# A change to a kernel

A Trainium2 kernel in Tile for eight cores. Each change is traced through the code before it is run; then its result is given, and at the end why.

## The inputs

From the reference program:

~~~python
D_MODEL = 1024
BATCH = 1
SEQ = 1024
DEPTH = 1
N_META = 16
GRID_W = 64
EPS = 1e-6
MLA_HEADS = 8
MLA_NOPE = 128
MLA_ROPE = 64
MLA_V = 128
MLA_Q_RANK = 256
MLA_KV_RANK = 256
MLA_WIDTH = MLA_HEADS * MLA_V
ROPE_BASE = 10000.0
Q_BLOCK = 128
NA_HEADS = 16
NA_HEAD_DIM = 64
NA_WIDTH = NA_HEADS * NA_HEAD_DIM
NA_WIN_R = 8
NA_WIN_C = 16
D_INNER = MLA_WIDTH + NA_WIDTH
IN_SIZES = (MLA_Q_RANK, MLA_KV_RANK, MLA_ROPE, MLA_WIDTH, NA_WIDTH, NA_WIDTH, NA_WIDTH, NA_WIDTH)
D_IN_PROJ = sum(IN_SIZES)
kernel_name = "hybrid_mla_neighbourhood_attention_encoder_layer"
_drawn_inputs = setup_float32
def setup_float32(seed: int = 0) -> dict:
    key = jax.random.key(0)
    ks = jax.random.split(key, 20)
    f32 = jnp.float32
    def nrm(k, shape, scale):
        return jax.random.normal(k, shape, f32) * scale
    def gain(k, shape):
        return 1.0 + 0.05 * jax.random.normal(k, shape, f32)
    return {
        "x": jax.random.normal(ks[0], (BATCH, SEQ, D_MODEL), f32),
        "meta_tokens": nrm(ks[1], (N_META, D_MODEL), 1.0),
        "norm_w": gain(ks[2], (DEPTH, D_MODEL)),
        "w_in": nrm(ks[3], (DEPTH, D_MODEL, D_IN_PROJ), D_MODEL ** -0.5),
        "q_lat_norm_w": gain(ks[4], (DEPTH, MLA_Q_RANK)),
        "kv_lat_norm_w": gain(ks[5], (DEPTH, MLA_KV_RANK)),
        "w_uq": nrm(ks[6], (DEPTH, MLA_Q_RANK, MLA_HEADS * (MLA_NOPE + MLA_ROPE)), MLA_Q_RANK ** -0.5),
        "w_ukv": nrm(ks[7], (DEPTH, MLA_KV_RANK, MLA_HEADS * (MLA_NOPE + MLA_V)), MLA_KV_RANK ** -0.5),
        "mla_qn_w": gain(ks[8], (DEPTH, MLA_NOPE)),
        "mla_qpe_w": gain(ks[9], (DEPTH, MLA_ROPE)),
        "mla_kn_w": gain(ks[10], (DEPTH, MLA_NOPE)),
        "mla_kpe_w": gain(ks[11], (DEPTH, MLA_ROPE)),
        "na_q_norm_w": gain(ks[12], (DEPTH, NA_HEAD_DIM)),
        "na_k_norm_w": gain(ks[13], (DEPTH, NA_HEAD_DIM)),
        "na_rel_bias": nrm(ks[14], (DEPTH, NA_HEADS, 2 * NA_WIN_R - 1, 2 * NA_WIN_C - 1), 0.5),
        "na_meta_bias": nrm(ks[15], (DEPTH, NA_HEADS, N_META), 0.5),
        "w_out": nrm(ks[16], (DEPTH, D_INNER, D_MODEL), D_INNER ** -0.5),
    }
def setup_float32(seed=0):
    import zlib
    import numpy as np
    out = dict(_drawn_inputs(seed))
    spreads = {}
    factors = {'norm_w': 7.907,
     'q_lat_norm_w': 8.0,
     'kv_lat_norm_w': 8.0,
     'mla_qn_w': 8.0,
     'mla_qpe_w': 8.0,
     'mla_kn_w': 8.0,
     'mla_kpe_w': 8.0,
     'na_q_norm_w': 8.0,
     'na_k_norm_w': 8.0,
     'na_meta_bias': 5.907}
    for name, (base, spread) in spreads.items():
        noise = np.random.default_rng([zlib.crc32(name.encode()), seed]).standard_normal(out[name].shape)
        drawn = base * np.exp(spread * noise) if base else spread * noise
        out[name] = jnp.asarray(drawn.astype(out[name].dtype))
    for name, factor in factors.items():
        out[name] = (out[name] * factor).astype(out[name].dtype)
    return out
def setup_inputs():
    return {k: jnp.asarray(v).astype(jnp.bfloat16) for k, v in setup_float32(0).items()}
~~~

## The kernel

This version passes the check below. Parts that the changes do not touch are left out, as marked.

~~~python
import numpy as np
import ml_dtypes
import concourse.bass as bass
from concourse import mybir
from concourse import replica_groups as RG
from contextlib import ExitStack
ALU = mybir.AluOpType
AF = mybir.ActivationFunctionType
AX = mybir.AxisListType
BF = mybir.dt.bfloat16
FH = mybir.dt.float16
F32 = mybir.dt.float32
EPS = 1e-6
ALL = [list(range(8))]
# ... lines 15 to 23 left out
def _tables():
# ... lines 25 to 29 left out
    ident = np.eye(128)
# ... lines 31 to 42 left out
    rope_m = np.zeros((128, 128), np.float32)
    rope_m[0:16] = rope[0:16]
    const = np.concatenate([b(ident), ident.astype(np.float16).view(ml_dtypes.bfloat16), b(mask), b(anti_p),
                            rope_m.view(ml_dtypes.bfloat16)], 1)
    return rope, np.ascontiguousarray(const).view(np.float32)
def kernel(tc, ins, outs):
    nc = tc.nc
    w_in, w_out = ins["w_in"], ins["w_out"]
    out = outs[0]
    rope_np, const_np = _tables()
    rope_d = nc.inline_tensor(rope_np, name="rope_tab")
    const_d = nc.inline_tensor(const_np, name="const_tab")
    sdma, gdma, adma = nc.sync.dma_start, nc.gpsimd.dma_start, nc.scalar.dma_start
    pid_s = nc.sync.partition_id()
    def bcast(src, n):
        return bass.AP(tensor=src.tensor, offset=src.offset, ap=[[0, 128], [1, n]])
    def row(src):
        return src.rearrange("(a b) -> a b", a=1)
# ... lines 61 to 66 stand in the diff
        def T(shape, dt, name):
            return cp.tile(shape, dt, name=name)
        def S(shape=(128, 512)):
            return sp_.tile(list(shape), F32, name="s")
        def O(shape):
            return op_.tile(list(shape), F32, name="o")
        def TP(dt):
            return tpp.tile([128, 8, 128], dt, name="tp")
        def after(first, then):
            tc.add_manual_dep(then.ins, first.ins.name,
                              mybir.DependencyInfo(mybir.DependencyClass.Sync, mybir.DependencyReason.DATA))
        E = mybir.EngineType
        manual = tc.manual_schedule(engines={E.PE, E.DVE, E.Activation, E.Pool, E.SP})
        manual.__enter__()
        x_own = T([128, 1024], BF, "x_own")
        sdma(out=x_own[:], in_=ins["x"][0])
        const_f = T([128, 384], F32, "const")
        adma(out=const_f[:], in_=const_d[:])
        const = const_f[:].bitcast(BF)
        ident = const[:, 0:128]
        identh = const[:, 128:256].bitcast(FH)
        mask = const[:, 256:320]
        anti = const[0:64, 320:512]
        rope_m = const[0:16, 512:768].bitcast(F32).unsqueeze(1)
        nw8 = T([8, 128], BF, "nw8")
        sdma(out=nw8[:], in_=ins["norm_w"][0].rearrange("(k p) -> k p", p=128))
        wl = T([128, 8, 576], BF, "wl")
        w_v = w_in[0].rearrange("(k p) c -> p k c", p=128)
        sdma(out=wl[:, 0:4, :], in_=w_v[:, 0:4, 0:576])
        vst = T([8, 128], BF, "vst")
        rst = T([30, 64], BF, "rst")
        nc.vector.memset(rst[:], 0.0)
        rel_v = ins["na_rel_bias"][0].rearrange("h r c -> (h r) c")
# ... lines 100 to 102 left out
        sdma(out=vst[0:2, :], in_=ins["q_lat_norm_w"][0].rearrange("(k p) -> k p", p=128))
        sdma(out=vst[2:4, :], in_=ins["kv_lat_norm_w"][0].rearrange("(k p) -> k p", p=128))
        rope_own = T([128, 1, 128], F32, "rope_own")
        sdma(out=rope_own[:, 0, :], in_=rope_d[bass.ds(pid_s * 128 + 16, 128), :])
        xm = T([16, 1024], BF, "xm")
        adma(out=xm[:], in_=ins["meta_tokens"][:])
        mb = T([128, 2, 16], BF, "mb")
        sdma(out=mb[:].rearrange("p a b -> p (a b)"), in_=bcast(ins["na_meta_bias"][0].rearrange("a b -> (a b)"), 32))
        wn = T([128, 8, 640], BF, "wn")
        offs = [1600, 2624, 3648, 576, 4672]
        for g in range(3):
            sdma(out=wn[:, :, g * 128:(g + 1) * 128], in_=w_v[:, :, bass.ds(pid_s * 128 + offs[g], 128)])
        wuq = T([128, 2, 192], BF, "wuq")
        wukv = T([128, 2, 256], BF, "wukv")
        rope_q = T([128, 8, 128], F32, "rope_q")
        late0 = [sdma(out=wuq[:], in_=ins["w_uq"][0].rearrange("(k p) c -> p k c", p=128)),
                 sdma(out=wukv[:], in_=ins["w_ukv"][0].rearrange("(k p) c -> p k c", p=128))]
        late1 = []
        for g in range(3, 5):
            late1.append(sdma(out=wn[:, :, g * 128:(g + 1) * 128], in_=w_v[:, :, bass.ds(pid_s * 128 + offs[g], 128)]))
        late1.append(sdma(out=rope_q[:], in_=rope_d[16:1040, :].rearrange("(t p) c -> p t c", p=128)))
        wo = T([128, 16, 1024], BF, "wo")
        wo_v = w_out[0].rearrange("(k p) c -> p k c", p=128)
        late2 = []
        for k in (0, 4, 8, 12):
            late2.append(sdma(out=wo[:, k:k + 4, :], in_=wo_v[:, k:k + 4, :]))
        gdma(out=vst[4:5, :], in_=row(ins["mla_qn_w"][0]))
        gdma(out=vst[5:6, :], in_=row(ins["mla_kn_w"][0]))
        for i, nm_ in ((6, "na_q_norm_w"), (7, "na_k_norm_w")):
            w_ = ins[nm_][0]
            gdma(out=vst[i:i + 1, :].rearrange("a (b c) -> a b c", b=2),
                 in_=bass.AP(tensor=w_.tensor, offset=w_.offset, ap=[[64, 1], [0, 2], [1, 64]]))
        pew = T([128, 2, 64], BF, "pew")
        gdma(out=pew[:, 1, :], in_=bcast(ins["mla_kpe_w"][0], 64))
        gdma(out=pew[:, 0, :], in_=bcast(ins["mla_qpe_w"][0], 64))
        mhalf = T([128, 16], F32, "mhalf")
        nc.vector.memset(mhalf[:], -0.5)
        NP = 4
        PNI = [T([128, 640], BF, f"pni{i}") for i in range(NP)]
        PNE = [T([128, 640], BF, f"pne{i}") for i in range(NP)]
        PM = [T([128, 1152], BF, f"pm{i}") for i in range(2)]
        Vm = T([128, 9, 129], BF, "Vm")
        qpe = T([128, 8, 128], FH, "qpe")
        rrel = T([64, 2, 16], BF, "rrel")
        lw = T([128, 5], F32, "lw")
        kTz = T([128, 2, 1040], FH, "kTz")
        Vna = T([128, 8, 2, 65], BF, "Vna")
        Vx = T([128, 5, 2, 65], BF, "Vx")
        gs = T([128, 8, 256], F32, "gs")
        qkn = T([128, 9, 256], FH, "qkn")
        jkn = [T([128, 4, 65], F32, f"jkn{i}") for i in range(2)]
        jkm = [T([128, 3, 129], F32, f"jkm{i}") for i in range(2)]
# ... lines 155 to 176 left out
        def eps_pow(dst, src, n, p=128):
# ... lines 178 to 180 left out
        sndh = T([128, 8, 128], FH, "sndh")
        hT = T([128, 8, 8, 128], FH, "hT")
        hm = T([128, 8, 16], FH, "hm")
# ... lines 184 to 210 left out
        h_ = h_norm(x_own[:], 128, ssq)
# ... lines 212 to 214 left out
        every = T([128, 8, 5, 128], FH, "every")
        msn = T([128, 5, 16], FH, "msn")
        with tc.collective(replica_groups=ALL, shared_outs=[hT[:], every[:]], sems=2) as cc:
            inc = cc.remote_dma_broadcast_einops(hT[:], sndh[:], remote_sem=cc.sems[0], repeat="R p a f -> S p R a f")
            cc.wait_inc(cc.sems[0], inc, acquire=[hT[:]])
# ... lines 220 to 224 left out
            wq2 = T([128, 2], F32, "wq2")
            nc.vector.tensor_scalar(wq2[:, 0:1], vec[:, 4:5], vec[:, 5:6], 128 * 192 ** -0.5, ALU.mult, ALU.mult)
            nc.vector.tensor_scalar(wq2[:, 1:2], vec[:, 6:7], vec[:, 7:8], 8.0, ALU.mult, ALU.mult)
            pewf = T([128, 2, 64], F32, "pewf")
            nc.vector.tensor_scalar(pewf[:, 0, :], pew[:, 0, :], 8 * 192 ** -0.5, None, ALU.mult)
            nc.vector.tensor_copy(pewf[:, 1, :], pew[:, 1, :])
            def rope_w(dst, tab, w, n):
                p = tab.shape[0]
                nc.vector.tensor_tensor(dst[:, :, 0:64], tab[:, :, 0:64], w.unsqueeze(1).to_broadcast([p, n, 64]), op=ALU.mult)
                nc.vector.tensor_tensor(dst[:, :, 64:96], tab[:, :, 64:96],
                                        w[:, 32:64].unsqueeze(1).to_broadcast([p, n, 32]), op=ALU.mult)
                nc.vector.tensor_tensor(dst[:, :, 96:128], tab[:, :, 96:128],
                                        w[:, 0:32].unsqueeze(1).to_broadcast([p, n, 32]), op=ALU.mult)
            def rope_apply(dst, src, tab, p, n):
                t1 = cp.tile([128, n, 64], F32, name=f"rope1_{n}", tag=f"rope1_{n}")
                t2 = cp.tile([128, n, 64], F32, name=f"rope2_{n}", tag=f"rope2_{n}")
                nc.vector.tensor_tensor(t1[0:p], src, tab[:, :, 0:64], op=ALU.mult)
                nc.vector.tensor_tensor(t2[0:p, :, 0:32], src[:, :, 32:64], tab[:, :, 64:96], op=ALU.mult)
                nc.vector.tensor_tensor(t2[0:p, :, 32:64], src[:, :, 0:32], tab[:, :, 96:128], op=ALU.mult)
                nc.vector.tensor_tensor(dst, t1[0:p], t2[0:p], op=ALU.add)
            rope_w(rope_own[:], rope_own[:], pewf[:, 1, :], 1)
            rmw = T([16, 1, 128], F32, "rmw")
            rope_w(rmw[:], rope_m, pewf[0:16, 1, :], 1)
            def lat_mm(lhs, p, with_q):
                pb = S()
                pk = O([128, 64])
                c0 = 0 if with_q else 256
                for k in range(8):
                    nc.tensor.matmul(pb[0:p, c0:512], lhsT=lhs[:, k, :], rhs=wl[:, k, c0:512], start=k == 0, stop=k == 7)
                    nc.tensor.matmul(pk[0:p], lhsT=lhs[:, k, :], rhs=wl[:, k, 512:576], start=k == 0, stop=k == 7)
                return pb, pk
            def lat_stats(pb, pk, p, with_q):
                ms = T([128, 3], F32, f"lat_ms{p}")
                tot = T([128, 3], F32, f"lat_tot{p}")
                jk = wk.tile([128, 256], F32, name="jk256")
                i0 = 0 if with_q else 1
                for i, (src, n) in enumerate([(pb[0:p, 0:256], 256), (pb[0:p, 256:512], 256), (pk[0:p], 64)]):
                    if i >= i0:
                        sq = nc.scalar.activation(jk[0:p, 0:n], src, AF.Square, scale=n ** -0.5, accum_out=ms[0:p, i:i + 1])
                eps_pow(tot[0:p, i0:3], ms[0:p, i0:3], 3 - i0, p)
                return tot, sq
            def lat_norm(pb, pk, tot, p, ropetab, with_q):
                ln = T([128, 640], FH, f"lat_n{p}")
                nc.vector.memset(ln[0:p, 576:640], 0.0)
                nc.scalar.activation(ln[0:p, 256:512], pb[0:p, 256:512], AF.Copy, scale=tot[0:p, 1:2])
                kp = T([128, 1, 64], F32, f"kp{p}")
                nc.vector.tensor_scalar(kp[0:p, 0, :], pk[0:p], tot[0:p, 2:3], None, ALU.mult)
                if with_q:
                    nc.vector.tensor_scalar(ln[0:p, 0:256], pb[0:p, 0:256], tot[0:p, 0:1], None, ALU.mult)
                rope_apply(ln[0:p, 512:576].unsqueeze(1), kp[0:p], ropetab, p, 1)
                return ln
            def lat_tr(ln, p, dst, with_q):
                tp = TP(FH)
                b0 = 0 if with_q else 2
                for i in range(b0, 5):
                    nc.tensor.transpose(tp[:, i, 0:p], ln[0:p, i * 128:(i + 1) * 128], identh[0:p, 0:p])
                return nc.vector.tensor_tensor(dst[:, b0:5, :], tp[:, b0:5, 0:p],
                                               lw[:, b0:5].unsqueeze(2).to_broadcast([128, 5 - b0, p]), op=ALU.mult)
            X = T([128, 32, 64], BF, "X")
            def toep_mm(q):
                pb = S([128, 16, 32])
                for kc in range(16):
                    o = 63 - (q * 16 + kc)
                    nc.tensor.matmul(pb[:, kc, :], lhsT=anti[:, o:o + 128], rhs=rrel[:].rearrange("p a b -> p (a b)"), start=True, stop=True)
                return pb
            def toep_ev(q, pb):
                nc.vector.tensor_tensor(X[:, :, q * 16:(q + 1) * 16].rearrange("p a k -> p k a"), pb[:],
                                        mask[:, q * 16:(q + 1) * 16].unsqueeze(2).to_broadcast([128, 16, 32]), op=ALU.add)
            pb, pk = lat_mm(sndh, 128, True)
            late_memsets()
            hm_ = h_norm(xm[:], 16, ssqm)
            tpb = [toep_mm(0), toep_mm(1)]
            tot, sq = lat_stats(pb, pk, 128, True)
            for d in late0:
                after(sq, d)
            toep_ev(0, tpb[0])
            ln = lat_norm(pb, pk, tot, 128, rope_own[:], True)
            toep_ev(1, tpb[1])
            h_transpose(hm_, 16, hm)
            ev = lat_tr(ln, 128, snd, True)
            for d in late1:
                after(ev, d)
            inc = cc.remote_dma_broadcast_einops(every[:], snd[:], remote_sem=cc.sems[1], repeat="R p a f -> S p R a f")
            cc.wait_inc(cc.sems[1], inc, acquire=[every[:]])
        tpb = [toep_mm(2), toep_mm(3)]
        toep_ev(2, tpb[0])
        toep_ev(3, tpb[1])
        pb, pk = lat_mm(hm, 16, False)
# ... lines 313 to 319 stand in the diff
            nc.gpsimd.tensor_copy(XI[:, hh, 0:576], Xf[:, hh, 3 * 64:12 * 64])
            nc.gpsimd.tensor_copy(XI[:, hh, 576:592], mb[:, hh, :])
# ... lines 322 to 564 stand in the diff
                dst = RG.logical_to_physical_core_id(base, 0)
# ... lines 566 to 574 stand in the diff
~~~

## The check

Each version is built for the chip and then run in the instruction-level simulator with its race detector on. The run must end, and the outputs must be finite and agree with the reference within bounds. A version can fail by a data race, a semaphore race, a deadlock, NaN or inf, wrong values, a read of memory that it has not written, or a refusal by the build. The simulator fills memory that was never written with NaN and refuses most reads of bytes that still belong to an earlier tile. Tile gives a tile its slot at its first write; tiles of one tag take their slots in the order in which the code first writes them, while other ready work may be reordered; a deadlock over slots is found when the kernel is built. The race detector takes semaphore waits and drains, with what follows from them, as order. Queue order serves between TensorE's matmuls and transposes, except in the row-tile case below; on another engine it does not order a compute instruction's write after an earlier compute instruction's read, whatever the distance. It also counts as data races, when nothing orders them, two engines on one PSUM bank and 32-partition quadrant, reads included; two matmuls from different row tiles of one tiling mode into one bank and quadrant; and two Pool instructions in which different Q7 cores both read or both write the same 16 partitions, the cores being counted from each operand's start partition. A wait on an engine's compute instruction covers its earlier compute instructions. Most reads of SBUF or PSUM bytes last written under another tensor's name are refused, padding included.

## Change 1, to the kernel above

~~~diff
--- before.py
+++ after.py
@@ -61,6 +61,7 @@
     with ExitStack() as st:
         cp = st.enter_context(tc.sbuf_pool(name="const", bufs=1))
         wk = st.enter_context(tc.sbuf_pool(name="work", bufs=3))
+        sm = st.enter_context(tc.sbuf_pool(name="small", bufs=8))
         sp_ = st.enter_context(tc.psum_pool(name="s", bufs=4))
         tpp = st.enter_context(tc.psum_pool(name="tp", bufs=2))
         op_ = st.enter_context(tc.psum_pool(name="op", bufs=2))
@@ -313,7 +314,6 @@
         tot, sq = lat_stats(pb, pk, 16, False)
         ln = lat_norm(pb, pk, tot, 16, rmw[:], False)
         lat_tr(ln, 16, msn, False)
-        manual.__exit__(None, None, None)
         Xf = X[:].rearrange("p (h i) k -> p h (i k)", h=2)
         XI = T([128, 2, 592], BF, "XI")
         for hh in range(2):
@@ -322,243 +322,330 @@
             nc.gpsimd.memset(XI[0:64, hh, 512:576], -30000.0)
             nc.gpsimd.memset(XI[64:128, hh, 0:64], -30000.0)
         qT = T([128, 1024], FH, "qT")
-        def qk_norm(pb, p, jk, dst):
-            nc.scalar.activation(jk[0:p, :, 0:64], pb.rearrange("p (a b) -> p a b", b=64), AF.Square)
-            ms = wk.tile([128, 4], F32, name="ms4")
-            nc.vector.tensor_reduce(ms[0:p], jk[0:p], AX.X, ALU.add)
-            r = wk.tile([128, 4], F32, name="r4")
-            nc.gpsimd.tensor_tensor(r[0:p], ms[0:p], mhalf[0:p, 0:4], op=ALU.pow)
-            nc.vector.tensor_tensor(dst.rearrange("p (a b) -> p a b", b=64), pb.rearrange("p (a b) -> p a b", b=64),
-                                    r[0:p].unsqueeze(2).to_broadcast([p, 4, 64]), op=ALU.mult)
-        pb = S()
-        for k in range(8):
-            nc.tensor.matmul(pb[0:16, 0:384], lhsT=hm[:, k, :], rhs=wn[:, k, 0:384], start=k == 0, stop=k == 7)
-        qk_norm(pb[0:16, 0:256], 16, jkn[1], qkn[0:16, 8, :])
-        vm_src = pb[0:16, 256:384].rearrange("p (h d) -> p h d", h=2)
-        nc.scalar.copy(Vx[0:16, 4, :, 0:64], vm_src)
-        for i in range(4):
-            nc.scalar.copy(Vx[64:80, i, :, 0:64], vm_src)
-        tp = TP(FH)
-        nc.tensor.transpose(tp[:, 0, 0:16], qkn[0:16, 8, 128:256], identh[0:16, 0:16])
-        nc.vector.tensor_copy(kTz[0:64, 0, 1024:1040], tp[0:64, 0, 0:16])
-        nc.vector.tensor_copy(kTz[64:128, 1, 1024:1040], tp[64:128, 0, 0:16])
-        def in_qkv(t):
-            pb = S()
-            for k in range(8):
-                nc.tensor.matmul(pb[:, 0:384], lhsT=hT[:, t, k, :], rhs=wn[:, k, 0:384], start=k == 0, stop=k == 7)
-            qk_norm(pb[:, 0:256], 128, jkn[t % 2], qkn[:, t, :])
-            nc.scalar.copy(Vna[:, t, :, 0:64], pb[:, 256:384].rearrange("p (h d) -> p h d", h=2))
-            if t >= 4:
-                nc.gpsimd.tensor_copy(Vx[0:64, t - 4, :, :], Vna[0:64, t, :, :])
-            if t % 4 == 3:
-                tp = TP(FH)
-                for i in range(4):
-                    nc.tensor.transpose(tp[:, i, :], qkn[:, t - 3 + i, 0:128], identh)
-                    nc.tensor.transpose(tp[:, 4 + i, :], qkn[:, t - 3 + i, 128:256], identh)
-                sl = slice((t - 3) * 128, (t + 1) * 128)
-                nc.vector.tensor_scalar(qT[:, sl], tp[:, 0:4, :].rearrange("p a b -> p (a b)"), wq2[:, 1:2], None, ALU.mult)
-                nc.vector.tensor_copy(kTz[0:64, 0, sl], tp[0:64, 4:8, :].rearrange("p a b -> p (a b)"))
-                nc.scalar.copy(kTz[64:128, 1, sl], tp[64:128, 4:8, :].rearrange("p a b -> p (a b)"))
-        def in_g(t):
-            pg = O([128, 256])
-            for k in range(8):
-                nc.tensor.matmul(pg[:], lhsT=hT[:, t, k, :], rhs=wn[:, k, 384:640], start=k == 0, stop=k == 7)
-            th = wk.tile([128, 256], F32, name="th")
-            nc.scalar.activation(th[:], pg[:], AF.Tanh, scale=0.5)
-            return nc.vector.scalar_tensor_tensor(gs[:, t, :], th[:], 1.0, pg[:], ALU.add, ALU.mult)
         qnT = T([128, 1024], FH, "qnT")
         qpT = T([128, 1024], FH, "qpT")
         knT = T([128, 1040], FH, "knT")
         mq = T([128, 9, 2, 128], FH, "mq")
         qpr = T([128, 8, 64], F32, "qpr")
-        def up_proj(t):
-            p = 128 if t < 8 else 16
-            src = every[:, t] if t < 8 else msn
-            jk = jkm[t % 2]
-            pb = S([128, 448])
-            if t < 8:
+        yT = [sndh[:].bitcast(BF), h_[:].bitcast(BF).rearrange("p (a b) -> p a b", b=128)]
+        yr = [T([128, 8, 128], BF, f"yr{i}") for i in range(2)]
+        smx = T([128, 8, 16], F32, "smx")
+        nmx = T([128, 8], F32, "nmx")
+        vmeta = T([16, 2, 64], BF, "vmeta")
+        EDGE = {0: 7, 1: 5, 6: 3, 7: 1}
+        cnt = {"i": 0, "e": 0, "m": 0}
+        flat = lambda ap: ap.rearrange("p a b -> p (a b)")
+        class Unit:
+            def a(self): pass
+            def b0(self): pass
+            def b1(self): pass
+            def c(self): pass
+            def dp(self): pass
+            def dn(self): pass
+            def dv(self): pass
+            def e(self): pass
+            def f(self): pass
+        class InQKV(Unit):
+            def __init__(self, t):
+                self.t, self.p = t, (128 if t < 8 else 16)
+            def a(self):
+                self.pb = S()
+                for k in range(8):
+                    l = hT[:, self.t, k, :] if self.t < 8 else hm[:, k, :]
+                    nc.tensor.matmul(self.pb[0:self.p, 0:384], lhsT=l, rhs=wn[:, k, 0:384], start=k == 0, stop=k == 7)
+            def c(self):
+                t, p, pb = self.t, self.p, self.pb
+                jk = jkn[t % 2]
+                nc.scalar.activation(jk[0:p, :, 0:64], pb[0:p, 0:256].rearrange("p (a b) -> p a b", b=64), AF.Square)
+                v = pb[0:p, 256:384].rearrange("p (h d) -> p h d", h=2)
+                nc.scalar.copy(Vna[:, t, :, 0:64] if t < 8 else vmeta[:], v)
+                ms = sm.tile([128, 4], F32, name="ms4")
+                nc.vector.tensor_reduce(ms[0:p], jk[0:p], AX.X, ALU.add)
+                self.r = sm.tile([128, 4], F32, name="r4")
+                nc.gpsimd.tensor_tensor(self.r[0:p], ms[0:p], mhalf[0:p, 0:4], op=ALU.pow)
+                if t == 8:
+                    for i in range(4):
+                        nc.gpsimd.tensor_copy(Vx[64:80, i, :, 0:64], vmeta[:])
+                    nc.gpsimd.tensor_copy(Vx[0:16, 4, :, 0:64], vmeta[:])
+                elif t >= 4:
+                    nc.gpsimd.tensor_copy(Vx[0:64, t - 4, :, :], Vna[0:64, t, :, :])
+            def dn(self):
+                t, p = self.t, self.p
+                nc.vector.tensor_tensor(qkn[0:p, t, :].rearrange("p (a b) -> p a b", b=64),
+                                        self.pb[0:p, 0:256].rearrange("p (a b) -> p a b", b=64),
+                                        self.r[0:p].unsqueeze(2).to_broadcast([p, 4, 64]), op=ALU.mult)
+        class InG(Unit):
+            def __init__(self, t):
+                self.t = t
+            def a(self):
+                self.pg = O([128, 256])
+                for k in range(8):
+                    nc.tensor.matmul(self.pg[:], lhsT=hT[:, self.t, k, :], rhs=wn[:, k, 384:640], start=k == 0, stop=k == 7)
+            def c(self):
+                th = wk.tile([128, 256], F32, name="th")
+                nc.scalar.activation(th[:], self.pg[:], AF.Tanh, scale=0.5)
+                nc.vector.scalar_tensor_tensor(gs[:, self.t, :], th[:], 1.0, self.pg[:], ALU.add, ALU.mult)
+        class QKT(Unit):
+            def __init__(self, g):
+                self.g = g
+            def a(self):
+                self.tp = TP(FH)
+                if self.g == 2:
+                    nc.tensor.transpose(self.tp[:, 0, 0:16], qkn[0:16, 8, 128:256], identh[0:16, 0:16])
+                    return
+                for i in range(4):
+                    nc.tensor.transpose(self.tp[:, i, :], qkn[:, self.g * 4 + i, 0:128], identh)
+                for i in range(4):
+                    nc.tensor.transpose(self.tp[:, 4 + i, :], qkn[:, self.g * 4 + i, 128:256], identh)
+            def c(self):
+                tp = self.tp
+                if self.g == 2:
+                    nc.vector.tensor_copy(kTz[0:64, 0, 1024:1040], tp[0:64, 0, 0:16])
+                    nc.vector.tensor_copy(kTz[64:128, 1, 1024:1040], tp[64:128, 0, 0:16])
+                    return
+                sl = slice(self.g * 512, self.g * 512 + 512)
+                nc.scalar.activation(qT[:, sl], flat(tp[:, 0:4, :]), AF.Copy, scale=wq2[:, 1:2])
+                nc.vector.tensor_copy(kTz[0:64, 0, sl], flat(tp[0:64, 4:8, :]))
+                nc.vector.tensor_copy(kTz[64:128, 1, sl], flat(tp[64:128, 4:8, :]))
+        class Up(Unit):
+            def __init__(self, t):
+                self.t, self.p = t, (128 if t < 8 else 16)
+            def a(self):
+                t, p = self.t, self.p
+                src = every[:, t] if t < 8 else msn
+                self.pb = pb = S([128, 448])
+                if t < 8:
+                    for b in range(2):
+                        nc.tensor.matmul(pb[:, 0:192], lhsT=src[:, b, :], rhs=wuq[:, b, :], start=b == 0, stop=b == 1)
                 for b in range(2):
-                    nc.tensor.matmul(pb[:, 0:192], lhsT=src[:, b, :], rhs=wuq[:, b, :], start=b == 0, stop=b == 1)
-            for b in range(2):
-                mm = nc.tensor.matmul(pb[0:p, 192:448], lhsT=src[:, 2 + b, 0:p], rhs=wukv[:, b, :], start=b == 0, stop=b == 1)
-            if t == 0:
-                for d in late2:
-                    after(mm, d)
-            ms = wk.tile([128, 4], F32, name="ms4")
-            r = wk.tile([128, 4], F32, name="r4")
-            qk = pb[:, 0:384].rearrange("p (a b) -> p a b", b=192)[:, :, 0:128]
-            if t < 8:
-                nc.scalar.activation(jk[:, 0:2, 0:128], qk, AF.Square)
-                nc.scalar.activation(jk[:, 2, 0:64], pb[:, 128:192], AF.Square)
-                nc.vector.tensor_reduce(ms[:, 0:3], jk[:], AX.X, ALU.add)
-                nc.gpsimd.tensor_tensor(r[:, 0:3], ms[:, 0:3], mhalf[:, 0:3], op=ALU.pow)
-                nc.vector.tensor_tensor(mq[:, t], qk, r[:, 0:2].unsqueeze(2).to_broadcast([128, 2, 128]), op=ALU.mult)
-                nc.scalar.activation(qpr[:, t, :], pb[:, 128:192], AF.Copy, scale=r[:, 2:3])
-            else:
-                nc.scalar.activation(jk[0:p, 1, 0:128], pb[0:p, 192:320], AF.Square)
-                nc.vector.tensor_reduce(ms[0:p, 1:2], jk[0:p, 1, :], AX.X, ALU.add)
-                nc.gpsimd.tensor_tensor(r[0:p, 1:2], ms[0:p, 1:2], mhalf[0:p, 0:1], op=ALU.pow)
-                nc.vector.tensor_scalar(mq[0:p, t, 1, :], pb[0:p, 192:320], r[0:p, 1:2], None, ALU.mult)
-            nc.scalar.copy(Vm[0:p, t, 0:128], pb[0:p, 320:448])
-            if t == 8:
-                tp = TP(FH)
-                nc.tensor.transpose(tp[:, 0, 0:16], mq[0:16, 8, 1, :], identh[0:16, 0:16])
-                nc.vector.tensor_copy(knT[:, 1024:1040], tp[:, 0, 0:16])
-            elif t % 4 == 3:
-                rope_apply(qpe[:, t - 3:t + 1, 0:64], qpr[:, t - 3:t + 1, :], rope_q[:, t - 3:t + 1, :], 128, 4)
-                sl = slice((t - 3) * 128, (t + 1) * 128)
+                    mm = nc.tensor.matmul(pb[0:p, 192:448], lhsT=src[:, 2 + b, 0:p], rhs=wukv[:, b, :], start=b == 0, stop=b == 1)
+                if t == 0:
+                    for d in late2:
+                        after(mm, d)
+                self.qk = pb[:, 0:384].rearrange("p (a b) -> p a b", b=192)[:, :, 0:128]
+            def c(self):
+                t, p, pb = self.t, self.p, self.pb
+                jk = jkm[t % 2]
+                ms = sm.tile([128, 4], F32, name="ms4")
+                self.r = r = sm.tile([128, 4], F32, name="r4")
+                if t < 8:
+                    nc.scalar.activation(jk[:, 0:2, 0:128], self.qk, AF.Square)
+                    nc.scalar.activation(jk[:, 2, 0:64], pb[:, 128:192], AF.Square)
+                    nc.scalar.copy(Vm[0:p, t, 0:128], pb[0:p, 320:448])
+                    nc.vector.tensor_reduce(ms[:, 0:3], jk[:], AX.X, ALU.add)
+                    nc.gpsimd.tensor_tensor(r[:, 0:3], ms[:, 0:3], mhalf[:, 0:3], op=ALU.pow)
+                else:
+                    nc.scalar.activation(jk[0:p, 1, 0:128], pb[0:p, 192:320], AF.Square)
+                    nc.scalar.copy(Vm[0:p, t, 0:128], pb[0:p, 320:448])
+                    nc.vector.tensor_reduce(ms[0:p, 1:2], jk[0:p, 1, :], AX.X, ALU.add)
+                    nc.gpsimd.tensor_tensor(r[0:p, 1:2], ms[0:p, 1:2], mhalf[0:p, 0:1], op=ALU.pow)
+            def dn(self):
+                t, p, r = self.t, self.p, self.r
+                if t < 8:
+                    nc.vector.tensor_tensor(mq[:, t], self.qk, r[:, 0:2].unsqueeze(2).to_broadcast([128, 2, 128]), op=ALU.mult)
+                    nc.scalar.activation(qpr[:, t, :], self.pb[:, 128:192], AF.Copy, scale=r[:, 2:3])
+                else:
+                    nc.vector.tensor_scalar(mq[0:p, t, 1, :], self.pb[0:p, 192:320], r[0:p, 1:2], None, ALU.mult)
+        class UpT(Unit):
+            def __init__(self, g):
+                self.g = g
+            def a(self):
+                g = self.g
+                self.tp = tp = TP(FH)
+                if g == 2:
+                    nc.tensor.transpose(tp[:, 0, 0:16], mq[0:16, 8, 1, :], identh[0:16, 0:16])
+                    return
+                for i in range(4):
+                    nc.tensor.transpose(tp[:, i, :], mq[:, g * 4 + i, 0, :], identh)
+                for i in range(4):
+                    nc.tensor.transpose(tp[:, 4 + i, :], mq[:, g * 4 + i, 1, :], identh)
+            def c(self):
+                g, tp = self.g, self.tp
+                if g == 2:
+                    nc.vector.tensor_copy(knT[:, 1024:1040], tp[:, 0, 0:16])
+                    return
+                sl = slice(g * 512, g * 512 + 512)
+                nc.scalar.activation(qnT[:, sl], flat(tp[:, 0:4, :]), AF.Copy, scale=wq2[:, 0:1])
+                nc.vector.tensor_copy(knT[:, sl], flat(tp[:, 4:8, :]))
+                rope_apply(qpe[:, g * 4:g * 4 + 4, 0:64], qpr[:, g * 4:g * 4 + 4, :], rope_q[:, g * 4:g * 4 + 4, :], 128, 4)
+            def dp(self):
+                g = self.g
+                if g == 2:
+                    return
                 tp = TP(FH)
                 for i in range(4):
-                    nc.tensor.transpose(tp[:, i, :], mq[:, t - 3 + i, 0, :], identh)
-                    nc.tensor.transpose(tp[:, 4 + i, :], mq[:, t - 3 + i, 1, :], identh)
-                nc.vector.tensor_scalar(qnT[:, sl], tp[:, 0:4, :].rearrange("p a b -> p (a b)"), wq2[:, 0:1], None, ALU.mult)
-                nc.scalar.copy(knT[:, sl], tp[:, 4:8, :].rearrange("p a b -> p (a b)"))
-                tp = TP(FH)
-                for i in range(4):
-                    nc.tensor.transpose(tp[:, i, :], qpe[:, t - 3 + i, :], identh)
-                nc.scalar.copy(qpT[:, sl], tp[:, 0:4, :].rearrange("p a b -> p (a b)"))
-        yT = [T([128, 8, 128], BF, f"yT{i}") for i in range(2)]
-        yr = [T([128, 8, 128], BF, f"yr{i}") for i in range(2)]
-        cnt = {"i": 0, "e": 0}
-        EDGE = {0: 7, 1: 5, 6: 3, 7: 1}
-        def na_tile(t):
-            edge = t in EDGE
-            t0 = min(max(t - 2, 0), 4)
-            lhs = qT[:, t * 128:(t + 1) * 128]
-            o2 = O([128, 2, 65])
-            sb2 = S([128, 2, 80])
-            for hh in range(2):
-                sa = S()
-                nc.tensor.matmul(sa[:], lhsT=lhs, rhs=kTz[:, hh, t0 * 128:t0 * 128 + 512], start=True, stop=True)
-                if not edge:
-                    nc.tensor.matmul(sb2[:, hh, 0:64], lhsT=lhs, rhs=kTz[:, hh, t0 * 128 + 512:t0 * 128 + 576], start=True, stop=True)
-                nc.tensor.matmul(sb2[:, hh, 64:80], lhsT=lhs, rhs=kTz[:, hh, 1024:1040], start=True, stop=True)
-                sbias = wk.tile([128, 592], F32, name="sbias")
-                nm = wk.tile([128, 3], F32, name="nm")
-                if edge:
-                    n = 528
-                    b1, b2 = Xf[:, hh, EDGE[t] * 64:EDGE[t] * 64 + 512], mb[:, hh, :]
-                    s2 = sb2[:, hh, 64:80]
-                else:
-                    n = 592
-                    b1, b2 = XI[:, hh, 0:512], XI[:, hh, 512:592]
-                    s2 = sb2[:, hh, :]
-                nc.vector.tensor_tensor_reduce(sbias[:, 0:512], sa[:], b1, -1.0, 3.0e38, ALU.add, ALU.min, nm[:, 0:1])
-                nc.vector.tensor_tensor_reduce(sbias[:, 512:n], s2, b2, -1.0, 3.0e38, ALU.add, ALU.min, nm[:, 1:2])
-                nc.vector.tensor_tensor(nm[:, 2:3], nm[:, 0:1], nm[:, 1:2], op=ALU.min)
-                if edge:
-                    P = PNE[cnt["e"] % NP]
-                    cnt["e"] += 1
-                else:
-                    P = PNI[cnt["i"] % NP]
-                    cnt["i"] += 1
-                nc.scalar.activation(P[:, 0:n], sbias[:, 0:n], AF.Exp, bias=nm[:, 2:3], scale=-1.0)
+                    nc.tensor.transpose(tp[:, i, :], qpe[:, g * 4 + i, :], identh)
+                nc.vector.tensor_copy(qpT[:, g * 512:g * 512 + 512], flat(tp[:, 0:4, :]))
+        class RopeW(Unit):
+            def c(self):
+                rope_w(rope_q[:], rope_q[:], pewf[:, 0, :], 8)
+        class NA(Unit):
+            def __init__(self, t):
+                self.t = t
+                self.edge = t in EDGE
+                self.t0 = min(max(t - 2, 0), 4)
+            def a(self):
+                t, t0 = self.t, self.t0
+                lhs = qT[:, t * 128:(t + 1) * 128]
+                self.rem = O([128, 2, 80])
+                for hh in range(2):
+                    if not self.edge:
+                        nc.tensor.matmul(self.rem[:, hh, 0:64], lhsT=lhs, rhs=kTz[:, hh, t0 * 128 + 512:t0 * 128 + 576], start=True, stop=True)
+                    nc.tensor.matmul(self.rem[:, hh, 64:80], lhsT=lhs, rhs=kTz[:, hh, 1024:1040], start=True, stop=True)
+                self.sa = []
+                for hh in range(2):
+                    sa = S()
+                    nc.tensor.matmul(sa[:], lhsT=lhs, rhs=kTz[:, hh, t0 * 128:t0 * 128 + 512], start=True, stop=True)
+                    self.sa.append(sa)
+            def bias(self, hh):
+                e = self.edge
+                b1 = Xf[:, hh, EDGE[self.t] * 64:EDGE[self.t] * 64 + 512] if e else XI[:, hh, 0:512]
+                nc.vector.tensor_tensor_reduce(self.sb[hh][:, 0:512], self.sa[hh][:], b1, -1.0, 3.0e38, ALU.add, ALU.min, self.nm[:, hh, 0:1])
+            def b0(self):
+                e = self.edge
+                self.n = n = 528 if e else 592
+                self.sb = [wk.tile([128, 592], F32, name="sbias") for _ in range(2)]
+                self.nm = nm = sm.tile([128, 2, 3], F32, name="nmn")
+                for hh in range(2):
+                    b2 = mb[:, hh, :] if e else XI[:, hh, 512:592]
+                    s2 = self.rem[:, hh, 64:80] if e else self.rem[:, hh, :]
+                    nc.vector.tensor_tensor_reduce(self.sb[hh][:, 512:n], s2, b2, -1.0, 3.0e38, ALU.add, ALU.min, nm[:, hh, 1:2])
+                self.bias(0)
+            def b1(self):
+                self.bias(1)
+                nc.vector.tensor_tensor(self.nm[:, :, 2:3], self.nm[:, :, 0:1], self.nm[:, :, 1:2], op=ALU.min)
+            def c(self):
+                self.P = []
+                for hh in range(2):
+                    k = "e" if self.edge else "i"
+                    P = (PNE if self.edge else PNI)[cnt[k] % NP]
+                    cnt[k] += 1
+                    nc.scalar.activation(P[:, 0:self.n], self.sb[hh][:, 0:self.n], AF.Exp, bias=self.nm[:, hh, 2:3], scale=-1.0)
+                    self.P.append(P)
+            def dp(self):
+                self.tp = []
+                self.PT = [wk.tile([128, 5, 128], BF, name="ptn") for _ in range(2)]
+                for hh in range(2):
+                    tp = TP(BF)
+                    for j in range(5):
+                        nc.tensor.transpose(tp[:, j, :], self.P[hh][:, j * 128:(j + 1) * 128], ident)
+                    self.tp.append(tp)
+                nc.scalar.copy(self.PT[0][:], self.tp[0][:, 0:5, :])
+            def dv(self):
+                nc.vector.tensor_copy(self.PT[1][:], self.tp[1][:, 0:5, :])
+            def e(self):
+                t = self.t
+                o2 = O([128, 2, 65])
+                for hh in range(2):
+                    for j in range(5):
+                        rhs = Vna[:, self.t0 + j, hh, :] if j < 4 else Vx[:, 4 if self.edge else t - 2, hh, :]
+                        nc.tensor.matmul(o2[:, hh, :], lhsT=self.PT[hh][:, j, :], rhs=rhs, start=j == 0, stop=j == 4)
+                ri = sm.tile([128, 2], F32, name="ri")
+                nc.vector.reciprocal(ri[:], flat(o2[:, :, 64:65]))
+                self.y = wk.tile([128, 128], BF, name="yn")
+                yo = wk.tile([128, 128], F32, name="yo")
+                for hh in range(2):
+                    nc.scalar.activation(yo[:, hh * 64:hh * 64 + 64], o2[:, hh, 0:64], AF.Copy, scale=ri[:, hh:hh + 1])
+                nc.gpsimd.tensor_tensor(self.y[:], yo[:], gs[:, t, 128:256], op=ALU.mult)
+            half = 0
+            def f(self):
                 tp = TP(BF)
-                for j in range(5):
-                    nc.tensor.transpose(tp[:, j, :], P[:, j * 128:(j + 1) * 128], ident)
-                PT = wk.tile([128, 5, 128], BF, name="ptn")
-                if hh == 0:
-                    nc.vector.tensor_copy(PT[:], tp[:, 0:5, :])
-                else:
-                    nc.scalar.copy(PT[:], tp[:, 0:5, :])
-                for j in range(5):
-                    rhs = Vna[:, t0 + j, hh, :] if j < 4 else Vx[:, 4 if edge else t - 2, hh, :]
-                    nc.tensor.matmul(o2[:, hh, :], lhsT=PT[:, j, :], rhs=rhs, start=j == 0, stop=j == 4)
-            ri = wk.tile([128, 2], F32, name="ri")
-            nc.vector.reciprocal(ri[:], o2[:, :, 64:65].rearrange("p a b -> p (a b)"))
-            y = wk.tile([128, 128], BF, name="yn")
-            yo = wk.tile([128, 128], F32, name="yo")
-            for hh in range(2):
-                nc.scalar.activation(yo[:, hh * 64:hh * 64 + 64], o2[:, hh, 0:64], AF.Copy, scale=ri[:, hh:hh + 1])
-            nc.gpsimd.tensor_tensor(y[:], yo[:], gs[:, t, 128:256], op=ALU.mult)
-            tp = TP(BF)
-            last = nc.tensor.transpose(tp[:, 0, :], y[:], ident)
-            nc.vector.tensor_copy(yT[0][:, t, :], tp[:, 0, :])
-            return last
-        smx = T([128, 8, 16], F32, "smx")
-        nmx = T([128, 8], F32, "nmx")
-        def mla_meta():
-            ob = O([128, 8, 16])
-            for t in range(8):
-                ql = slice(t * 128, (t + 1) * 128)
-                nc.tensor.matmul(ob[:, t, :], lhsT=qnT[:, ql], rhs=knT[:, 1024:1040], start=True, stop=False)
-                nc.tensor.matmul(ob[:, t, :], lhsT=qpT[:, ql], rhs=msn[:, 4, :], start=False, stop=True)
-            nc.scalar.copy(smx[:], ob[:])
-            nc.vector.tensor_reduce(nmx[:], smx[:], AX.X, ALU.max, negate=True)
-        def mla_tile(t):
-            ql = slice(t * 128, (t + 1) * 128)
-            sc = [S(), S()]
-            for c in range(2):
-                nc.tensor.matmul(sc[c][:], lhsT=qnT[:, ql], rhs=knT[:, c * 512:(c + 1) * 512], start=True, stop=False)
-            for c in range(2):
-                nc.tensor.matmul(sc[c][:], lhsT=qpT[:, ql], rhs=every[:, c * 4:(c + 1) * 4, 4, :], start=False, stop=True)
-            nm = wk.tile([128, 3], F32, name="nm")
-            for c in range(2):
-                nc.vector.tensor_reduce(nm[:, c:c + 1], sc[c][:], AX.X, ALU.max, negate=True)
-            nc.vector.scalar_tensor_tensor(nm[:, 2:3], nm[:, 0:1], nm[:, 1:2], nmx[:, t:t + 1], ALU.min, ALU.min)
-            P = PM[t % 2]
-            for c in range(2):
-                nc.scalar.activation(P[:, c * 512:(c + 1) * 512], sc[c][:], AF.Exp, bias=nm[:, 2:3])
-            nc.scalar.activation(P[:, 1024:1040], smx[:, t, :], AF.Exp, bias=nm[:, 2:3])
-            PT = wk.tile([128, 9, 128], BF, name="ptm")
-            for h in range(2):
-                n = 4 + h
-                tp = TP(BF)
-                for j in range(n):
-                    nc.tensor.transpose(tp[:, j, :], P[:, (h * 4 + j) * 128:(h * 4 + j + 1) * 128], ident)
-                if h == 0:
-                    nc.scalar.copy(PT[:, 0:4, :], tp[:, 0:4, :])
-                else:
-                    nc.vector.tensor_copy(PT[:, 4:9, :], tp[:, 0:5, :])
-            o2 = O([128, 129])
-            for j in range(9):
-                nc.tensor.matmul(o2[:], lhsT=PT[:, j, :], rhs=Vm[:, j, :], start=j == 0, stop=j == 8)
-            ri = wk.tile([128, 2], F32, name="ri")
-            nc.vector.reciprocal(ri[:, 0:1], o2[:, 128:129])
-            y = wk.tile([128, 128], BF, name="yn")
-            yo = wk.tile([128, 128], F32, name="yo")
-            nc.scalar.activation(yo[:], o2[:, 0:128], AF.Copy, scale=ri[:, 0:1])
-            nc.gpsimd.tensor_tensor(y[:], yo[:], gs[:, t, 0:128], op=ALU.mult)
-            tp = TP(BF)
-            last = nc.tensor.transpose(tp[:, 0, :], y[:], ident)
-            nc.vector.tensor_copy(yT[1][:, t, :], tp[:, 0, :])
-            return last
-        def a2a(i):
-            with tc.collective(replica_groups=ALL, shared_outs=[yr[i][:]], sems=1) as cc:
-                inc = cc.remote_dma_broadcast_einops(yr[i][:], yT[i][:], remote_sem=cc.sems[0], rearrange="R p S f -> S p R f")
-                cc.wait_inc(cc.sems[0], inc, acquire=[yr[i][:]])
-        for t in range(4):
-            in_qkv(t)
-        for t in range(4):
-            in_g(t)
-        rope_w(rope_q[:], rope_q[:], pewf[:, 0, :], 8)
-        for t in [8] + list(range(8)):
-            up_proj(t)
-        mla_meta()
-        order = "M0 I4 N0 G4 M1 I5 N1 G5 M2 I6 G6 M3 I7 G7 N2 M4 N3 M5 N4 M6 N5 M7 A1 N6 N7 A0".split()
-        for o in order:
-            last = {"M": mla_tile, "I": in_qkv, "G": in_g, "N": na_tile, "A": a2a}[o[0]](int(o[1]))
-            if o == "N7":
-                lastn = last
-            if o == "G5":
-                with tc.issue_after(last.ins):
-                    for i in range(2):
-                        nc.vector.memset(yr[i][:, 0, 0:2], 0.0)
+                nc.tensor.transpose(tp[:, 0, :], self.y[:], ident)
+                nc.vector.tensor_copy(yT[self.half][:, self.t, :], tp[:, 0, :])
+        class MetaS(Unit):
+            def a(self):
+                self.ob = ob = O([128, 8, 16])
+                for t in range(8):
+                    ql = slice(t * 128, (t + 1) * 128)
+                    nc.tensor.matmul(ob[:, t, :], lhsT=qnT[:, ql], rhs=knT[:, 1024:1040], start=True, stop=False)
+                    nc.tensor.matmul(ob[:, t, :], lhsT=qpT[:, ql], rhs=msn[:, 4, :], start=False, stop=True)
+            def c(self):
+                nc.scalar.copy(smx[:], self.ob[:])
+                nc.vector.tensor_reduce(nmx[:], smx[:], AX.X, ALU.max, negate=True)
+        class MLA(Unit):
+            half = 1
+            def __init__(self, t):
+                self.t = t
+            def a(self):
+                ql = slice(self.t * 128, (self.t + 1) * 128)
+                self.sc = sc = [S(), S()]
+                for c in range(2):
+                    nc.tensor.matmul(sc[c][:], lhsT=qnT[:, ql], rhs=knT[:, c * 512:(c + 1) * 512], start=True, stop=False)
+                    nc.tensor.matmul(sc[c][:], lhsT=qpT[:, ql], rhs=every[:, c * 4:(c + 1) * 4, 4, :], start=False, stop=True)
+            def b0(self):
+                self.nm = sm.tile([128, 3], F32, name="nmm")
+                nc.vector.tensor_reduce(self.nm[:, 0:1], self.sc[0][:], AX.X, ALU.max, negate=True)
+            def b1(self):
+                nm = self.nm
+                nc.vector.tensor_reduce(nm[:, 1:2], self.sc[1][:], AX.X, ALU.max, negate=True)
+                nc.vector.scalar_tensor_tensor(nm[:, 2:3], nm[:, 0:1], nm[:, 1:2], nmx[:, self.t:self.t + 1], ALU.min, ALU.min)
+            def c(self):
+                self.P = P = PM[cnt["m"] % 2]
+                cnt["m"] += 1
+                for c in range(2):
+                    nc.scalar.activation(P[:, c * 512:(c + 1) * 512], self.sc[c][:], AF.Exp, bias=self.nm[:, 2:3])
+                nc.scalar.activation(P[:, 1024:1040], smx[:, self.t, :], AF.Exp, bias=self.nm[:, 2:3])
+            def dp(self):
+                self.PT = wk.tile([128, 9, 128], BF, name="ptm")
+                self.tp = []
+                for h in range(2):
+                    tp = TP(BF)
+                    for j in range(4 + h):
+                        nc.tensor.transpose(tp[:, j, :], self.P[:, (h * 4 + j) * 128:(h * 4 + j + 1) * 128], ident)
+                    self.tp.append(tp)
+                nc.scalar.copy(self.PT[:, 0:4, :], self.tp[0][:, 0:4, :])
+            def dv(self):
+                nc.vector.tensor_copy(self.PT[:, 4:9, :], self.tp[1][:, 0:5, :])
+            def e(self):
+                o2 = O([128, 129])
+                for j in range(9):
+                    nc.tensor.matmul(o2[:], lhsT=self.PT[:, j, :], rhs=Vm[:, j, :], start=j == 0, stop=j == 8)
+                ri = sm.tile([128, 2], F32, name="ri")
+                nc.vector.reciprocal(ri[:, 0:1], o2[:, 128:129])
+                self.y = wk.tile([128, 128], BF, name="yn")
+                yo = wk.tile([128, 128], F32, name="yo")
+                nc.scalar.activation(yo[:], o2[:, 0:128], AF.Copy, scale=ri[:, 0:1])
+                nc.gpsimd.tensor_tensor(self.y[:], yo[:], gs[:, self.t, 0:128], op=ALU.mult)
+            f = NA.f
+        I, G, U, N, M = InQKV, InG, Up, NA, MLA
+        steps = [[I(0)], [I(1)], [I(2)], [I(3)], [I(8), U(8)], [G(0), U(0)], [G(1), U(1), QKT(0), RopeW()],
+                 [G(2), U(2), QKT(2)], [G(3), U(3)], [I(4), U(4), UpT(2)], [I(5), U(5)], [I(6), U(6), UpT(0)],
+                 [I(7), U(7)], [G(4), N(0)], [G(5), N(1)], [G(6), UpT(1), QKT(1)], [G(7), N(2)]]
+        n1 = len(steps)
+        steps += [[N(3)], [MetaS(), M(0)]] + [[u] for u in (N(4), M(1), N(5), M(2), N(6), M(3), N(7), M(4), M(5), M(6), M(7))]
+        order = [("dn", 1), ("a", 0), ("b0", 0), ("dp", 2), ("b1", 0), ("dv", 2), ("c", 0), ("e", 3), ("f", 4)]
+        def run_step(i):
+            for st_, lag in order:
+                if 0 <= i - lag < len(steps):
+                    for u in steps[i - lag]:
+                        getattr(u, st_)()
+                        if st_ == "f" and isinstance(u, NA) and u.t == 7:
+                            exchange(0)
+                        if st_ == "f" and isinstance(u, MLA) and u.t == 7:
+                            exchange(1)
+        def exchange(i):
+            inc = cc.remote_dma_broadcast_einops(yr[i][:], yT[i], remote_sem=cc.sems[i], rearrange="R p S f -> S p R f")
+            cc.wait_inc(cc.sems[i], inc, acquire=[yr[i][:]])
+        for i in range(n1):
+            run_step(i)
         res = [T([128, 256], BF, f"res{c}") for c in range(4)]
         fin = hT[:].rearrange("p r k f -> p r (k f)").bitcast(BF)
         finq = [fin[:, :, q * 256:(q + 1) * 256] for q in range(4)]
-        with tc.issue_after(lastn.ins):
-            pbs = [S([128, 256]) for q in range(4)]
+        o_v = out[0].rearrange("(a p) b -> p a b", p=128)
+        with tc.collective(replica_groups=ALL, shared_outs=[fin, yr[0][:], yr[1][:]], sems=6) as cc:
+            pbs = []
+            for i in range(n1, len(steps) + 4):
+                run_step(i)
+                q = i - len(steps)
+                if q >= 0:
+                    pbs.append(S([128, 256]))
+                    for R in range(8):
+                        nc.tensor.matmul(pbs[q][:], lhsT=yr[0][:, R, :], rhs=wo[:, 8 + R, q * 256:(q + 1) * 256], start=R == 0, stop=False)
             for q in range(4):
                 for R in range(8):
-                    nc.tensor.matmul(pbs[q][:], lhsT=yr[1][:, R, :], rhs=wo[:, R, q * 256:(q + 1) * 256], start=R == 0, stop=False)
-        o_v = out[0].rearrange("(a p) b -> p a b", p=128)
-        for q in range(4):
-            pq = pbs[q][:]
-            for R in range(8):
-                nc.tensor.matmul(pq, lhsT=yr[0][:, R, :], rhs=wo[:, 8 + R, q * 256:(q + 1) * 256], start=False, stop=R == 7)
-            nc.vector.tensor_tensor(res[q][:], pq, x_own[:, q * 256:(q + 1) * 256], op=ALU.add)
-        with tc.collective(replica_groups=ALL, shared_outs=[fin], sems=4) as cc:
+                    nc.tensor.matmul(pbs[q][:], lhsT=yr[1][:, R, :], rhs=wo[:, R, q * 256:(q + 1) * 256], start=False, stop=R == 7)
+                nc.vector.tensor_tensor(res[q][:], pbs[q][:], x_own[:, q * 256:(q + 1) * 256], op=ALU.add)
+            manual.__exit__(None, None, None)
             for arm in tc.SwitchCoreId(engines=[mybir.EngineType.Pool], n=128):
                 me = arm.logical % 8
                 base = arm.logical - me
@@ -566,9 +653,9 @@
                 ad = RG.CoreAddress.from_physical(dst)
                 masks = [RG.get_dma_mask_from_physical(RG.logical_to_physical_core_id(base + q, 0), dst) for q in range(8)]
                 for q in range(4):
-                    cc.remote_dma(finq[q][:, me, :], res[q][:], remote_sem=cc.sems[q], pid=ad.pnc, routing_id=ad.rid, dma_engine_mask=masks[me])
+                    cc.remote_dma(finq[q][:, me, :], res[q][:], remote_sem=cc.sems[2 + q], pid=ad.pnc, routing_id=ad.rid, dma_engine_mask=masks[me])
                 if me == 0:
                     for q in range(4):
-                        cc.wait_inc(cc.sems[q], sum(bin(m).count("1") for m in masks), acquire=[finq[q]])
+                        cc.wait_inc(cc.sems[2 + q], sum(bin(m).count("1") for m in masks), acquire=[finq[q]])
         for q in range(4):
             sdma(out=o_v[:, :, q * 256:(q + 1) * 256], in_=finq[q])
~~~

### Trace

**Step 1. The diff, hunk by hunk.**
- A pool `sm` ("small", `bufs=8`) is added. The PSUM pools keep `s` 4, `tp` 2 and `op` 2, eight banks in all.
- `manual.__exit__` leaves its place after `lat_tr(ln, 16, msn, False)` and now stands inside the last collective, before `SwitchCoreId`.
- The per-tile functions become `Unit` classes with stages a, b0, b1, c, dp, dn, dv, e, f. `yT` becomes views of `sndh` and `h_`. A new `vmeta` feeds `Vx` through Pool.
- `steps` and `order` run the stages with lags 0 to 4. The three collectives become one, with `sems=6` and `shared_outs=[fin, yr[0][:], yr[1][:]]`. The `yr` memsets are gone.
- The gather semaphores shift to `cc.sems[2 + q]`.

**Step 2. What order holds now.** `tc.manual_schedule(engines={E.PE, E.DVE, E.Activation, E.Pool, E.SP})` is open over the whole unit section, so each of the five engines takes its instructions in the order of the code. One step runs as dn(i-1), a(i), b0(i), dp(i-2), b1(i), dv(i-2), c(i), e(i-3), f(i-4). A tile written in `a` and read in `c` is therefore held across another unit's `dp`.

**Step 3. `s`, four slots.** `InQKV` and `Up` hold `pb` from a(i) to dn(i+1), and dn comes before the next a.
- Step 4, `[I(8), U(8)]`: the dn of `I(3)` comes first, then two tiles are taken.
- Step 10, `[I(5), U(5)]`: the two of step 9 are read in dn, then two are taken.
- Step 13, `[G(4), N(0)]`: dn frees those of `I(7)` and `U(7)`, then two `sa` are taken.
- An MLA step holds two `sc` until its c.

The end takes four `pbs` at i = len to len+3, when every `a` is done. At most four are held, so `s` closes.

**Step 4. `op`, two slots.** Step 14, `[G(5), N(1)]`, takes `pg` and `rem`. `rem` is read in b0 and `pg` in c. `o2` of stage e follows c. Step 18, `[MetaS(), M(0)]`, holds `ob` alone until c. No third tile is asked for while two are held.

**Step 5. `tp`, two slots, early steps.** `QKT.a` and `UpT.a` each take a `TP` and read it in their own `c`. `NA.dp` and `MLA.dp` take two; `UpT.dp` takes one for g < 2.
- Step 6: `QKT(0)` holds one; dp of step 4 has none.
- Step 7: `QKT(2)` holds one; dp of step 5 has none.
- Step 9: `UpT(2)` holds one; dp of step 7 has none.
- Step 11: `UpT(0)` holds one; dp of step 9 is `UpT(2).dp`, which returns at `if g == 2`.
- Step 13: no `TP` in a; dp of step 11 takes one and its copy to `qpT` frees it.

**Step 6. `tp` at step 15.** Counting the list gives index 13 `[G(4), N(0)]`, 14 `[G(5), N(1)]`, 15 `[G(6), UpT(1), QKT(1)]`, 16 `[G(7), N(2)]`. Is a third `TP` asked for while two are held? In step 15:
- a: `UpT(1)` writes its `self.tp = tp = TP(FH)` with eight transposes, call it A. `QKT(1)` writes its own, call it B. Both slots are taken.
- b0 does nothing for these units.
- dp: `steps[13]` holds `N(0)`. Its `tp = TP(BF)` is first written by `nc.tensor.transpose(tp[:, j, :], self.P[hh]...)`. It shares tag and pool with A and B, so it needs A's or B's slot.

The readers of A are `nc.scalar.activation(qnT[:, sl], ...)` and `nc.vector.tensor_copy(knT[:, sl], ...)`. Those of B are the `qT` activation and the two `kTz` copies. All stand in `c` of step 15, after this dp.

**Step 7. Can ACT and DVE run ahead to c and free a slot?** Each queue is followed.
- PE waits at the first transpose of `N(0).dp` for A's slot.
- ACT's next instruction in code order is `nc.scalar.copy(self.PT[0][:], self.tp[0][:, 0:5, :])`, the last line of that dp. It reads what PE has not written. `G(6)`'s tanh and the `qnT` activation are behind it.
- DVE's next is dv of `N(0)`, `nc.vector.tensor_copy(self.PT[1][:], self.tp[1][:, 0:5, :])`, which also needs PE. The `knT` and `kTz` copies are behind it.

A's release needs ACT's `qnT` activation, which is behind ACT's `PT[0]` copy, which needs PE's transpose, which needs the release of A or B. B's release needs the `qT` activation, behind the same copy. The cycle is closed on PE and ACT alone, and DVE adds a second one. The Trainium skill's PSUM page gives 8 banks per partition. Pools of 4 + 2 + 2 one-bank tiles use them all, so no third `tp` bank exists.

**Step 8. Would reordering open it?** Lifting `c` above `dp` would. But the manual section names PE, DVE and Activation, and its exit comes only after the `res` adds. In the version before, it had ended ahead of this part, so the scheduler could order that part itself.

**Step 9. `ptn`, three slots.** Step 16 has `N(1).dp` and dv ahead of `N(0).e`, so four `PT` tiles are wanted from `bufs=3`. The fourth's first write is DVE's dv, which waits for `N(0).e` on PE. PE reaches e without that copy, as `o2` can take the `rem` slot freed in b0. This pinches but closes no cycle by itself.

**Step 10. Aliases and exchanges.** `yT[0]` is a view of the same `sndh` tile, so the name is unchanged. `h_norm` is left out, so `h_`'s shape is not visible. The last reads of `hT` are in `G(7).a` at step 16, before the collective offers `fin` at step 17. `N(7).f` falls at step len-1 and `M(7).f` at len+3, so each exchange stands ahead of the `yr` matmuls.

The removed `yr` memsets need not be missed: `every` too is offered as a shared output two lines after it is declared, and the exchange fills all eight blocks.

**Step 11. New operands.** Pool's copies from `vmeta` into `Vx` and its `pow` touch SBUF only; the Trainium skill's GPSIMD page bars Pool from PSUM, and none of these operands is there. The copies move 16 partitions from start 0 to start 64, so the Pool-core pairing is a lesser question that only a run would reach.

**Step 12. Weighing.** The cycle at step 15 holds on every schedule that keeps the manual order, and it is met while the kernel is built, before any race or value could show. The other places are clean or come later. The forecast is a deadlock over the two `tp` slots: `UpT(1)` and `QKT(1)` hold both while `N(0).dp` asks for one ahead of their readers.

Verdict before the run: it deadlocks (chance of passing: 7 in 100).

### Result

The version deadlocked.

~~~text
concourse.bass_interp.DeadlockException: Deadlock detected!
Tile tp_931 (needed by I-932, InstMatmult from kernel.py::531) is waiting for a slot of tag 'tp' (without tag= or offset=, a tile's tag is its name) of pool 'tp' (bufs=2); all of that tag's slots are held by tp_911, tp_920.
If the tiles on a line above must be live at the same time, raise bufs= for their tag or give some of them another tag.
Core 0, ins I-933, InstMatmult from kernel.py::531 deadlocked waiting for instruction I-932, InstMatmult from kernel.py::531 to start in instruction I-933
Core 0, ins I-934, InstMatmult from kernel.py::531 deadlocked waiting for instruction I-933, InstMatmult from kernel.py::531 to start in instruction I-934
Core 0, ins I-936, InstMatmult from kernel.py::531 deadlocked waiting for instruction I-935, InstMatmult from kernels/tile_own_b
~~~

## Trying a fix

Step 6 found this: `tp_911` and `tp_920` are the tiles of `UpT(1)` and `QKT(1)`, and `tp_931`, needed by I-932, is `N(0).dp`'s. Both units need a step whose `dp` asks for none. Likewise misordered, `M(0).b1` reads `nmx` before `MetaS.c` writes it.

~~~diff
--- before.py
+++ after.py
@@ -560,5 +560,5 @@
                     nc.tensor.matmul(ob[:, t, :], lhsT=qnT[:, ql], rhs=knT[:, 1024:1040], start=True, stop=False)
                     nc.tensor.matmul(ob[:, t, :], lhsT=qpT[:, ql], rhs=msn[:, 4, :], start=False, stop=True)
-            def c(self):
+            def b0(self):
                 nc.scalar.copy(smx[:], self.ob[:])
                 nc.vector.tensor_reduce(nmx[:], smx[:], AX.X, ALU.max, negate=True)
@@ -611,5 +611,5 @@
         steps = [[I(0)], [I(1)], [I(2)], [I(3)], [I(8), U(8)], [G(0), U(0)], [G(1), U(1), QKT(0), RopeW()],
                  [G(2), U(2), QKT(2)], [G(3), U(3)], [I(4), U(4), UpT(2)], [I(5), U(5)], [I(6), U(6), UpT(0)],
-                 [I(7), U(7)], [G(4), N(0)], [G(5), N(1)], [G(6), UpT(1), QKT(1)], [G(7), N(2)]]
+                 [I(7), U(7)], [G(4), N(0)], [G(5), UpT(1), QKT(1), N(1)], [G(6)], [G(7), N(2)]]
         n1 = len(steps)
         steps += [[N(3)], [MetaS(), M(0)]] + [[u] for u in (N(4), M(1), N(5), M(2), N(6), M(3), N(7), M(4), M(5), M(6), M(7))]
~~~

At step 14 the lagging `dp` belongs to `[I(7), U(7)]` and takes no `TP`; `I(7)` and `U(7)` had their `dn` at step 13. At step 16 `UpT(1).dp` frees its tile by its own copy before `N(1).dp` needs a second. `MetaS.b0` now writes `nmx` ahead of `M(0).b1`. The `ptn` pinch at step 16 stays open through `rem`'s slot. Pool pairings and the merged collective, never reached so far, remain the larger risk. Chance of passing: 66 in 100.

The patched version passed the check.

The run confirms that moving the two transpose units ends the deadlock, and the patch cures it. `MetaS.b0` was not tested alone, and nothing was run on a chip. "Both units need a step whose `dp` asks for none" is too strong: readers placed ahead of `dp` would do too. By the code, moving one of the two would also open the cycle, since the two tiles of `N(0).dp` can pass through one free slot: the `PT[0]` copy needs only the first of them. Moving only one of the two was not run. Given up are the pairing with `G(6)` and the `smx` copy's place behind the `PT[0]` copy.

## Why change 1 failed

The rule comes from the pool and the section: tag `tp` has `bufs=2`, a further tile waits for a release, and `manual_schedule` keeps each named engine in code order, so a reader queued behind an instruction that itself needs the waiting stage cannot free a slot. Before change 1 each such tile was read straight after its transposes, and the manual section had already closed ahead of these lines.

On a chip. The build stops while the instructions are being ordered, so no program exists and nothing reaches a chip.

The trace in hindsight. Steps 6 and 7 decided it. One detail of step 11 is off: four of the five `vmeta` copies go to start 64, while the fifth writes `Vx[0:16, 4, :, 0:64]` and stays at start 0. The forecast does not rest on it.

Step 12 calls the other places clean or later, yet the trace never follows `nmx`. By the code, `M(0).b1` of step 18 reads it ahead of `MetaS.c`, its only printed writer. No run reached that on the failing version, so its verdict there is not known.

Step 8 leaned on an inference about how the manual section binds the scheduler; the deadlock is consistent with it.

The patched version leaves alone the `ptn` pinch of step 9, the dropped `yr` memsets, the `h_` view of step 10 and the Pool copies into `Vx` of step 11. Its pass settles those doubts for the check.

To carry over. When per-tile code is split into lagged stages under a manual schedule, count for each step the tiles of one tag that are written but whose readers come later in the code. If another stage in between asks for one more than `bufs`, check whether every held tile has a reader queued behind work that needs the waiting stage, such as that stage's own readers. Check too that units sharing a step do not read in an early stage what another writes in a later one.
